# A change to a kernel

A Trainium2 kernel in Tile. Each change is traced through the code before it is run; then its result is given, and at the end why.

## The reference

~~~python
import jax, jax.numpy as jnp
from jax import lax
import numpy as np
D_MODEL = 1024
BATCH = 1
SEQ = 1024
DEPTH = 1
EPS = 1e-6
MLA_HEADS = 8
MLA_NOPE = 64
MLA_ROPE = 32
MLA_VDIM = 64
MLA_Q_RANK = 384
MLA_KV_RANK = 256
MLA_QK = MLA_NOPE + MLA_ROPE
MLA_WIDTH = MLA_HEADS * MLA_VDIM
ROPE_THETA = 10000.0
Q_BLOCK = 128
GLA_HEADS = 4
GLA_DK = D_MODEL // 2
GLA_DV = D_MODEL
GLA_HK = GLA_DK // GLA_HEADS
GLA_HV = GLA_DV // GLA_HEADS
GLA_GATE_RANK = 16
GLA_GATE_NORM = 16.0
GLA_CHUNK = 64
SPLITS = (MLA_Q_RANK, MLA_KV_RANK, MLA_ROPE, MLA_WIDTH,
          GLA_DK, GLA_DK, GLA_DV, GLA_GATE_RANK, GLA_DV,
          D_MODEL, D_MODEL)
D_IN = sum(SPLITS)
kernel_name = 'hybrid_mla_gla_block'
def rmsnorm(x, g):
    xf = x.astype(jnp.float32)
    y = xf * lax.rsqrt(jnp.mean(xf * xf, axis=-1, keepdims=True) + EPS)
    return (y * g.astype(jnp.float32)).astype(x.dtype)
def rope_tables(positions):
    half = MLA_ROPE // 2
    freqs = ROPE_THETA ** (-jnp.arange(half, dtype=jnp.float32) / half)
    ang = positions.astype(jnp.float32)[..., None] * freqs
    return jnp.cos(ang)[:, :, None, :], jnp.sin(ang)[:, :, None, :]
def apply_rope(x, cos, sin):
    half = MLA_ROPE // 2
    x1 = x[..., :half].astype(jnp.float32)
    x2 = x[..., half:].astype(jnp.float32)
    return jnp.concatenate([x1 * cos - x2 * sin, x2 * cos + x1 * sin], axis=-1).astype(x.dtype)
def mla_attention(q, k, v):
    B, S, H, _ = q.shape
    nb = S // Q_BLOCK
    scale = MLA_QK ** -0.5
    qb = q.reshape(B, nb, Q_BLOCK, H, MLA_QK).transpose(1, 0, 2, 3, 4)
    kpos = jnp.arange(S)
    def block(args):
        i, qi = args
        s = jnp.einsum('bqhd,bkhd->bhqk', qi, k, preferred_element_type=jnp.float32) * scale
        qpos = i * Q_BLOCK + jnp.arange(Q_BLOCK)
        s = jnp.where(kpos[None, :] <= qpos[:, None], s, -jnp.inf)
        p = jax.nn.softmax(s, axis=-1)
        return jnp.einsum('bhqk,bkhd->bqhd', p.astype(v.dtype), v)
    o = lax.map(block, (jnp.arange(nb), qb))
    return o.transpose(1, 0, 2, 3, 4).reshape(B, S, H, MLA_VDIM)
def gla_chunked(q, k, v, log_a):
    B, S, H, DK = q.shape
    DV = v.shape[-1]
    C = GLA_CHUNK
    N = S // C
    def chunks(t):
        return t.reshape(B, N, C, H, t.shape[-1]).transpose(1, 0, 3, 2, 4).astype(jnp.float32)
    qc = chunks(q) * (DK ** -0.5)
    kc, vc, gc = chunks(k), chunks(v), chunks(log_a)
    b = jnp.cumsum(gc, axis=3)
    b_last = b[:, :, :, -1:, :]
    q_in = qc * jnp.exp(b)
    k_in = kc * jnp.exp(-b)
    k_st = kc * jnp.exp(b_last - b)
    causal = jnp.tril(jnp.ones((C, C), jnp.float32))
    attn = jnp.einsum('nbhid,nbhjd->nbhij', q_in, k_in) * causal
    o_intra = jnp.einsum('nbhij,nbhjv->nbhiv', attn, vc)
    def step(state, inp):
        q_i, k_i, v_i, dec = inp
        o = jnp.einsum('bhid,bhdv->bhiv', q_i, state)
        state = dec[:, :, 0, :, None] * state + jnp.einsum('bhjd,bhjv->bhdv', k_i, v_i)
        return state, o
    s0 = jnp.zeros((B, H, DK, DV), jnp.float32)
    _, o_inter = lax.scan(step, s0, (q_in, k_st, vc, jnp.exp(b_last)))
    o = o_intra + o_inter
    return o.transpose(1, 0, 3, 2, 4).reshape(B, S, H, DV)
def setup_inputs(seed: int = 0) -> dict:
    key = jax.random.key(seed)
    ks = jax.random.split(key, 20)
    def w(k, shape, fan_in):
        return jax.random.normal(k, shape, jnp.float32) * fan_in ** -0.5
    def gain(k, shape):
        return 1.0 + 0.02 * jax.random.normal(k, shape, jnp.float32)
    x = jax.random.normal(ks[0], (BATCH, SEQ, D_MODEL), jnp.float32)
    positions = (jnp.arange(SEQ, dtype=jnp.int32)[None, :]
                 + jax.random.randint(ks[1], (BATCH, 1), 0, 64, dtype=jnp.int32))
    return {
        'x': x,
        'positions': positions,
        'g_in': gain(ks[2], (DEPTH, D_MODEL)),
        'w_in': w(ks[3], (DEPTH, D_MODEL, D_IN), D_MODEL),
        'g_q': gain(ks[4], (DEPTH, MLA_Q_RANK)),
        'w_uq': w(ks[5], (DEPTH, MLA_Q_RANK, MLA_HEADS * MLA_QK), MLA_Q_RANK),
        'g_kv': gain(ks[6], (DEPTH, MLA_KV_RANK)),
        'w_ukv': w(ks[7], (DEPTH, MLA_KV_RANK, MLA_HEADS * (MLA_NOPE + MLA_VDIM)), MLA_KV_RANK),
        'w_gla_gate': w(ks[8], (DEPTH, GLA_GATE_RANK, GLA_DK), GLA_GATE_RANK),
        'b_gla_gate': 0.01 * jax.random.normal(ks[9], (DEPTH, GLA_DK), jnp.float32),
        'g_gla': gain(ks[10], (DEPTH, GLA_HV)),
        'w_proj_mla': w(ks[11], (DEPTH, MLA_WIDTH, D_MODEL), MLA_WIDTH),
        'w_proj_gla': w(ks[12], (DEPTH, GLA_DV, D_MODEL), GLA_DV),
        'w_out': w(ks[13], (DEPTH, D_MODEL, D_MODEL), D_MODEL),
        'g_final': gain(ks[14], (D_MODEL,)),
    }
def reference(x, positions, g_in, w_in, g_q, w_uq, g_kv, w_ukv, w_gla_gate, b_gla_gate,
              g_gla, w_proj_mla, w_proj_gla, w_out, g_final):
    B, S, _ = x.shape
    cos, sin = rope_tables(positions)
    split_points = [int(p) for p in np.cumsum(SPLITS)[:-1]]
    for l in range(DEPTH):
        h = rmsnorm(x, g_in[l])
        proj = h @ w_in[l]
        (c_q, c_kv, k_r, z_mla, q_g, k_g, v_g, a_lr, z_gla,
         gate_mla, gate_gla) = jnp.split(proj, split_points, axis=-1)
        q = (rmsnorm(c_q, g_q[l]) @ w_uq[l]).reshape(B, S, MLA_HEADS, MLA_QK)
        q = jnp.concatenate([q[..., :MLA_NOPE], apply_rope(q[..., MLA_NOPE:], cos, sin)], axis=-1)
        kv = (rmsnorm(c_kv, g_kv[l]) @ w_ukv[l]).reshape(B, S, MLA_HEADS, MLA_NOPE + MLA_VDIM)
        k_nope, v_mla = kv[..., :MLA_NOPE], kv[..., MLA_NOPE:]
        k_rope = apply_rope(k_r[:, :, None, :], cos, sin)
        k = jnp.concatenate([k_nope, jnp.broadcast_to(k_rope, (B, S, MLA_HEADS, MLA_ROPE))], axis=-1)
        o_mla = mla_attention(q, k, v_mla).reshape(B, S, MLA_WIDTH)
        y_mla = (o_mla * jax.nn.silu(z_mla)) @ w_proj_mla[l]
        log_a = jax.nn.log_sigmoid((a_lr @ w_gla_gate[l] + b_gla_gate[l]).astype(jnp.float32)) / GLA_GATE_NORM
        o_gla = gla_chunked(q_g.reshape(B, S, GLA_HEADS, GLA_HK),
                            k_g.reshape(B, S, GLA_HEADS, GLA_HK),
                            v_g.reshape(B, S, GLA_HEADS, GLA_HV),
                            log_a.reshape(B, S, GLA_HEADS, GLA_HK))
        o_gla = rmsnorm(o_gla, g_gla[l]).astype(x.dtype).reshape(B, S, GLA_DV)
        y_gla = (o_gla * jax.nn.silu(z_gla)) @ w_proj_gla[l]
        merged = jax.nn.sigmoid(gate_mla) * y_mla + jax.nn.sigmoid(gate_gla) * y_gla
        x = x + merged @ w_out[l]
    return rmsnorm(x, g_final)
_drawn_inputs = setup_inputs
def setup_inputs(seed=0):
    import zlib
    import numpy as np
    out = dict(_drawn_inputs(seed))
    spreads = {}
    factors = {'g_in': 4.277,
     'g_q': 8.0,
     'g_kv': 8.0,
     'b_gla_gate': 37.368,
     'g_gla': 30.802,
     'g_final': 8.284}
    for name, (base, spread) in spreads.items():
        noise = np.random.default_rng([zlib.crc32(name.encode()), seed]).standard_normal(out[name].shape)
        drawn = base * np.exp(spread * noise) if base else spread * noise
        out[name] = __import__('jax').numpy.asarray(drawn.astype(out[name].dtype))
    for name, factor in factors.items():
        out[name] = (out[name] * factor).astype(out[name].dtype)
    return out
~~~

## The kernel

This version passes the check below. Parts that the changes do not touch are left out, as marked.

~~~python
from contextlib import ExitStack
import concourse.bass as bass
import concourse.tile as tile
from concourse import mybir
from concourse._compat import with_exitstack
F32 = mybir.dt.float32
F32R = mybir.dt.float32r
BF16 = mybir.dt.bfloat16
I32 = mybir.dt.int32
AF = mybir.ActivationFunctionType
ALU = mybir.AluOpType
PSUM = bass.MemoryType.PSUM
DRAM = bass.MemoryType.DRAM
P = 128
D = 1024
T = 1024
TH = 512
KT = 8
EPS = 1e-6
HEADS = 8
SCALE = 96 ** -0.5
DKS = 128 ** -0.5
NEG = -1e30
V_GIN, V_GQ, V_GKV, V_GGLA, V_B, V_FREQ, V_SGN = 0, 8, 11, 13, 15, 19, 20
NVEC = 22
U_MISC, U_Q, U_K, U_ZG, U_CQ, U_CKV, U_ZM, U_GM, U_GG = 0, 1, 5, 9, 17, 20, 22, 26, 34
NUNIT = 42
INV2PI = 0.15915494309189535
MAGIC = 12582912.0
# ... lines 30 to 32 left out
PI_CLAMP = 3.1415925
HALF_PI = 1.5707963267948966
@with_exitstack
def hybrid_mla_gla_block_kernel(ctx: ExitStack, tc: tile.TileContext, x, xt, pos, vec, gfin, wf, wv, wgate,
                                wuqr, wqk, wuv, wpm, wpg, wo, idn_d, msk_d, rst_d, onh_d, spread_d, out):
    nc = tc.nc
    R = lambda ap: ap.bitcast(F32)
    def pool(name, bufs=1, space=None, stack=ctx, **kw):
        if space is not None:
            kw["space"] = space
        kw["reuse_waits"] = "tile"
        return stack.enter_context(tc.tile_pool(name=name, bufs=bufs, **kw))
    def mk(pl, shape, dt, tag, bufs=None):
        kw = {} if bufs is None else {"bufs": bufs}
        return pl.tile(shape, dt, tag=tag, name=tag, **kw)
    cst = pool("cst")
    wrp = pool("wraw", 3)
    whp = pool("whi", 3)
    wlp = pool("wlo", 2)
    xgp = pool("xg")
    up = pool("u")
    dram = pool("spill", 1, DRAM)
    pj = pool("pj", 3, PSUM)
    state = {"n": 0}
    def load_w(src, shape, lo_engine=None):
        n = shape[0] * shape[1] if len(shape) == 2 else shape[0] * shape[1] * shape[2]
        def view(t):
            f = t[:, 0:n]
            if len(shape) == 2:
                return f.rearrange("p (a b) -> p a b", a=shape[0])
            return f.rearrange("p (a b c) -> p a b c", a=shape[0], b=shape[1])
        raw = mk(wrp, [P, 1024], F32, "wraw")
        nc.sync.dma_start(out=view(raw), in_=src)
        hi = mk(whp, [P, 1024], F32R, "whi")
        nc.scalar.copy(out=hi[:, 0:n], in_=raw[:, 0:n])
        lo = mk(wlp, [P, 1024], F32R, "wlo")
        eng = lo_engine or nc.vector
        eng.tensor_tensor(out=lo[:, 0:n], in0=raw[:, 0:n], in1=R(hi[:, 0:n]), op=ALU.subtract)
        return view(hi), view(lo)
    def mm3(ps, pairs):
        n = len(pairs)
        for i, ((ah, al), (bh, bl)) in enumerate(pairs):
            nc.tensor.matmul(out=ps, lhsT=ah, rhs=bh, start=(i == 0), stop=False)
            nc.tensor.matmul(out=ps, lhsT=ah, rhs=bl, start=False, stop=False)
        for i, ((ah, al), (bh, bl)) in enumerate(pairs):
            nc.tensor.matmul(out=ps, lhsT=al, rhs=bh, start=False, stop=(i == n - 1))
    def split(hi, lo, src, lo_engine=None):
        nc.scalar.copy(out=hi, in_=src)
        (lo_engine or nc.vector).tensor_tensor(out=lo, in0=src, in1=R(hi), op=ALU.subtract)
    vecs = mk(cst, [P, NVEC], F32, "vecs")
    nc.sync.dma_start(out=vecs, in_=vec)
    def vcol(base, i=0):
        return vecs[:, base + i:base + i + 1]
    def load_xg(h):
        xh = mk(xgp, [P, KT, TH], F32R, "xh")
        xl = mk(xgp, [P, KT, TH], F32R, "xl")
# ... lines 89 to 102 left out
    idr = mk(cst, [P, P], F32R, "idr")
# ... lines 104 to 107 left out
    nc.scalar.copy(out=wgs[0:96, :], in_=gates_raw[0:96, 0:512])
# ... lines 109 to 111 left out
    msk = mk(cst, [P, 3, P], F32, "msk")
# ... lines 113 to 115 left out
    onh = mk(cst, [P, 256], F32R, "onh")
    nc.vector.tensor_copy(out=onh, in_=onh_raw[:, 0:256])
    spr_raw = mk(wrp, [P, 1024], F32, "wraw")
    nc.sync.dma_start(out=spr_raw[0:16, 0:512], in_=spread_d)
    spr = mk(cst, [16, 4, P], F32R, "spr")
    nc.vector.tensor_copy(out=spr, in_=spr_raw[0:16, 0:512].rearrange("p (a b) -> p a b", a=4))
    onec = mk(cst, [P, 1], F32, "onec")
    nc.vector.memset(onec, 1.0)
    one2 = mk(cst, [P, 2], F32, "one2")
    nc.vector.memset(one2, 1.0)
    hpi = mk(cst, [P, 1], F32, "hpi")
    nc.vector.memset(hpi, HALF_PI)
    mhalf = mk(cst, [P, 8], F32, "mhalf")
    nc.vector.memset(mhalf, -0.5)
    ggh = mk(cst, [P, 2], F32, "ggh")
    nc.vector.tensor_scalar(out=ggh, in0=vecs[:, V_GGLA:V_GGLA + 2], scalar1=0.5, scalar2=None, op0=ALU.mult)
    junk = mk(cst, [P, D], BF16, "junk")
    gst = [mk(cst, [P, 256], F32, f"gst{g}") for g in range(4)]
    ugd = dram.tile([8, P, TH], F32, tag="ugd", name="ugd")
    gtd = dram.tile([16, P, TH], F32, tag="gtd", name="gtd")
    vsp = dram.tile([P, 4, HEADS, P], F32R, tag="vsp", name="vsp")
    ksp = dram.tile([HEADS, 64, 2, TH], F32R, tag="ksp", name="ksp")
    def rsqrt_cols(dst, ssq, inv_n):
        n = ssq.shape[-1]
        ms = mk(up, [P, n], F32, f"ms{n}", bufs=2)
        nc.vector.tensor_scalar(out=ms, in0=ssq, scalar1=inv_n, scalar2=EPS, op0=ALU.mult, op1=ALU.add)
        nc.gpsimd.tensor_tensor(out=dst, in0=ms, in1=mhalf[:, 0:n], op=ALU.pow)
    def bcast_row(cols, dst):
        ps = mk(pj, [P, TH], F32, "pj")
        for t in range(4):
            nc.tensor.matmul(out=ps[:, t * P:(t + 1) * P], lhsT=cols[:, t:t + 1].broadcast_to([P, P]), rhs=idn,
                             start=True, stop=True)
        nc.scalar.copy(out=dst, in_=ps)
    for h in range(2):
        ssq = mk(up, [P, 4], F32, "ssq")
        for t in range(4):
            xr = mk(wrp, [P, 1024], F32, "wraw")
            nc.sync.dma_start(out=xr, in_=x[h, t])
            nc.scalar.activation(junk, xr, AF.Square, accum_out=ssq[:, t:t + 1])
        rcol = mk(up, [P, 4], F32, "rcol")
        rsqrt_cols(rcol, ssq, 1.0 / D)
        rbc = mk(up, [P, TH], F32, "rbc")
        bcast_row(rcol, rbc)
        xh, xl = xg.pop(h) if h in xg else load_xg(h)
        def proj(w, nk=KT):
            wh, wl = w
            ps = mk(pj, [P, TH], F32, "pj")
            mm3(ps, [((wh[:, k, :], wl[:, k, :]), (xh[:, k, :], xl[:, k, :])) for k in range(nk)])
            return ps
        def silu2(ps, dst, tmp_pool):
            zr = mk(tmp_pool, [P, TH], F32, "zr")
            nc.vector.tensor_tensor(out=zr, in0=ps, in1=rbc, op=ALU.mult)
            th = mk(tmp_pool, [P, TH], F32, "th")
            nc.scalar.activation(th, zr, AF.Tanh, scale=0.5)
            nc.vector.scalar_tensor_tensor(out=dst, in0=th, scalar=onec, in1=zr, op0=ALU.add, op1=ALU.mult)
        def gate(i, tmp_pool):
            ps = proj(load_w(wf[U_GM + i], (8, 128)))
            zr = mk(tmp_pool, [P, TH], F32, "zr")
            nc.vector.tensor_tensor(out=zr, in0=ps, in1=rbc, op=ALU.mult)
            th = mk(tmp_pool, [P, TH], F32, "th")
            nc.scalar.activation(th, zr, AF.Tanh, scale=0.5)
            nc.sync.dma_start(out=gtd[i], in_=th)
        krr = mk(up, [P, TH], F32, "krr")
        with ExitStack() as gs:
# ... lines 180 to 189 left out
            S = []
# ... lines 191 to 204 left out
            for g in range(4):
# ... lines 206 to 274 left out
                oraw = mk(gp2, [P, 4, 256], F32, "oraw")
                oss = mk(gp2, [P, 4], F32, "oss")
                for cp in range(2):
                    ups = mk(gps, [P, 2, 256], F32, "ups")
                    ops = mk(gps, [P, 2, 256], F32, "ops", bufs=2)
                    for a in range(2):
                        c = 2 * cp + a
                        cs = slice(c * P, (c + 1) * P)
                        if not (h == 1 and c == 3):
                            mm3(ups[:, a, :], [((kth[:, cs], ktl[:, cs]), (vh[:, c, :], vl[:, c, :]))])
                        prs = [((ath[:, c, :], atl[:, c, :]), (vh[:, c, :], vl[:, c, :]))]
                        if sh is not None:
                            prs.append(((qh[:, cs], ql[:, cs]), (sh, sl)))
                        mm3(ops[:, a, :], prs)
                        nc.scalar.copy(out=oraw[:, c, :], in_=ops[:, a, :])
                        nc.scalar.activation(junk[:, 0:256], oraw[:, c, :], AF.Square, accum_out=oss[:, c:c + 1])
                        if h == 1 and c == 3:
                            continue
                        sm = mk(gp2, [P, 256], F32, "sm")
                        if st is None:
                            nc.vector.tensor_copy(out=sm, in_=ups[:, a, :])
                        else:
                            nc.vector.tensor_tensor(out=sm, in0=ups[:, a, :], in1=st, op=ALU.add)
                        if c == 3:
                            nc.vector.tensor_scalar(out=gst[g], in0=sm, scalar1=dec[:, 4:5], scalar2=None, op0=ALU.mult)
                        else:
                            st = mk(gp2, [P, 256], F32, "st")
                            nc.vector.tensor_scalar(out=st, in0=sm, scalar1=dec[:, c + 1:c + 2], scalar2=None,
                                                    op0=ALU.mult)
                            sh = mk(gp2, [P, 256], F32R, "sh")
# ... lines 305 to 324 left out
        um = mk(up, [P, 4, TH], F32, "um")
        with ExitStack() as as_:
# ... lines 327 to 346 left out
            nc.scalar.activation(cn, tn, AF.Sin, scale=-1.0, bias=hpi)
            def latent(u0, n, gbase, width, tag):
                raws = mk(pp, [P, 3, TH], F32, "craw")
                sq = mk(pp, [P, TH], F32, "csq")
# ... lines 351 to 373 left out
                hi = mk(ap, [P, n, TH], F32R, "chi" + tag)
                lo = mk(ap, [P, n, TH], F32R, "clo" + tag)
                for i in range(n):
                    nc.vector.scalar_tensor_tensor(out=raws[:, i, :], in0=raws[:, i, :], scalar=vcol(gbase, i), in1=fb,
                                                   op0=ALU.mult, op1=ALU.mult)
                    split(hi[:, i, :], lo[:, i, :], raws[:, i, :], nc.gpsimd)
                return hi, lo
            kvh, kvl = latent(U_CKV, 2, V_GKV, 256, "k")
            qqh, qql = latent(U_CQ, 3, V_GQ, 384, "q")
            def rotate(raw, rows):
                sw = mk(pp, [P, TH], F32, "sw")
                nc.vector.stream_shuffle(out=sw[rows], in_=raw[rows], mask=[(i + 16) % 32 for i in range(32)])
                nc.gpsimd.tensor_tensor(out=sw[rows], in0=sw[rows], in1=sn[rows], op=ALU.mult)
                nc.vector.tensor_tensor(out=raw[rows], in0=raw[rows], in1=cn[rows], op=ALU.mult)
                nc.vector.tensor_tensor(out=raw[rows], in0=raw[rows], in1=sw[rows], op=ALU.add)
            kb = [mk(ap, [P, 2, T], F32R, f"kb{i}") for i in range(2)]
            rotate(krr, slice(96, 128))
            krs = mk(pp, [P, 2, TH], F32R, "krs")
            split(krs[96:128, 0, :], krs[96:128, 1, :], krr[96:128])
            tks = slice(h * TH, (h + 1) * TH)
            for i in range(2):
                nc.scalar.copy(out=kb[i][64:96, :, tks], in_=R(krs[96:128]))
                if h == 1:
                    nc.gpsimd.dma_start(out=kb[i][64:96, :, 0:TH], in_=krsp)
                nc.vector.tensor_copy(out=kb[i][96:98, 0, 0:nk * P], in_=onec[96:98].broadcast_to([2, nk * P]))
            if h == 0:
                krsp = dram.tile([32, 2, TH], F32R, tag="krsp", name="krsp")
                nc.gpsimd.dma_start(out=krsp, in_=krs[96:128])
            w = load_w(wuqr, (2, 3, 128))
            qr = mk(ap, [P, 2, 2, TH], F32R, "qr")
            for j in range(2):
                ps = mk(pj, [P, TH], F32, "pj")
                mm3(ps, [((w[0][:, j, k, :], w[1][:, j, k, :]), (qqh[:, k, :], qql[:, k, :])) for k in range(3)])
                qrr = mk(pp, [P, TH], F32, "qrr")
                nc.scalar.copy(out=qrr, in_=ps)
                rotate(qrr, slice(0, P))
                split(qr[:, j, 0, :], qr[:, j, 1, :], qrr)
            vm = mk(ap, [P, 4, HEADS, P], F32R, "vm")
            w = load_w(wuv, (2, 512))
            for t in range(4):
                ts_ = slice(t * P, (t + 1) * P)
                ps = mk(pj, [P, TH], F32, "pj")
                mm3(ps, [((kvh[:, k, ts_], kvl[:, k, ts_]), (w[0][:, k, :], w[1][:, k, :])) for k in range(2)])
                pv = ps.rearrange("p (a b) -> p a b", a=HEADS)
                nc.scalar.copy(out=vm[:, t, :, 0:64], in_=pv)
                nc.vector.tensor_tensor(out=vm[:, t, :, 64:128], in0=pv, in1=R(vm[:, t, :, 0:64]), op=ALU.subtract)
            if h == 0:
                nc.gpsimd.dma_start(out=vsp, in_=vm)
            ps_.close()
            lp = pool("loop", 1, stack=as_)
            ap2 = pool("att2", 2, stack=as_)
            ap3 = pool("att3", 3, stack=as_)
            rs = mk(aps_, [P, TH], F32, "rs")
            for j in range(4):
                w = load_w(wqk[j], (5, 128))
                qps = mk(pj, [P, TH], F32, "pj")
                mm3(qps, [((w[0][:, k, :], w[1][:, k, :]), (qqh[:, k, :], qql[:, k, :])) for k in range(3)])
                kps = mk(pj, [P, TH], F32, "pj")
                mm3(kps, [((w[0][:, 3 + k, :], w[1][:, 3 + k, :]), (kvh[:, k, :], kvl[:, k, :])) for k in range(2)])
                if h == 1:
                    vo = mk(ap2, [P, 4, 2, P], F32R, "vo")
                    nc.gpsimd.dma_start(out=vo, in_=vsp[:, :, 2 * j:2 * j + 2, :])
                for e in range(2):
                    hd = 2 * j + e
                    es = slice(64 * e, 64 * e + 64)
                    kk = kb[e]
                    nc.scalar.copy(out=kk[0:64, 0, tks], in_=kps[es])
                    nc.vector.tensor_tensor(out=kk[0:64, 1, tks], in0=kps[es], in1=R(kk[0:64, 0, tks]), op=ALU.subtract)
                    if h == 0:
                        nc.gpsimd.dma_start(out=ksp[hd], in_=kk[0:64, :, 0:TH])
                    else:
                        nc.gpsimd.dma_start(out=kk[0:64, :, 0:TH], in_=ksp[hd])
                    qt = mk(ap2, [P, 2, TH], F32R, "qt")
                    nc.scalar.copy(out=qt[0:64, 0, :], in_=qps[es])
                    nc.vector.tensor_tensor(out=qt[0:64, 1, :], in0=qps[es], in1=R(qt[0:64, 0, :]), op=ALU.subtract)
                    rr = slice(32 * (hd % 4), 32 * (hd % 4) + 32)
                    nc.gpsimd.tensor_copy(out=qt[64:96], in_=R(qr[rr, hd // 4]))
                    mx = mk(ap2, [P, 4, 2], F32, "mx")
                    for t in range(4):
                        parts = []
                        if h == 1:
                            parts.append((0, TH))
                        parts.append((h * TH, (t + 1) * P))
                        for b, (k0, n) in enumerate(parts):
                            ps = mk(aps_, [P, TH], F32, "sc", bufs=3)
                            nc.tensor.matmul(out=ps[:, 0:n], lhsT=qt[0:96, 0, t * P:(t + 1) * P],
                                             rhs=kk[0:96, 0, k0:k0 + n], start=True, stop=True)
                            if b == len(parts) - 1:
                                nc.vector.tensor_tensor(out=ps[:, n - P:n], in0=ps[:, n - P:n], in1=msk[:, 1, :],
                                                        op=ALU.add)
                            nc.vector.reduce_max(mx[:, t, b:b + 1], ps[:, 0:n], axis=mybir.AxisListType.X)
                    if h == 1:
                        m1 = mk(ap2, [P, 4, 1], F32, "m1")
                        nc.vector.tensor_tensor(out=m1, in0=mx[:, :, 0:1], in1=mx[:, :, 1:2], op=ALU.max)
                    else:
                        m1 = mx[:, :, 0:1]
                    mt = mk(ap2, [P, 4, 2], F32R, "mt")
                    nc.vector.tensor_scalar(out=mt[:, :, 0:1], in0=m1, scalar1=-1.0, scalar2=None, op0=ALU.mult)
                    nc.vector.scalar_tensor_tensor(out=mt[:, :, 1:2], in0=m1, scalar=-1.0, in1=R(mt[:, :, 0:1]),
                                                   op0=ALU.mult, op1=ALU.subtract)
                    ps = mk(aps_, [P, TH], F32, "sc", bufs=3)
                    for t in range(4):
                        nc.tensor.matmul(out=ps[0:2, t * P:(t + 1) * P], lhsT=mt[:, t, :], rhs=idr, start=True, stop=True)
                    nc.scalar.copy(out=qt[96:98, 0, :], in_=ps[0:2])
                    ov = mk(aps_, [P, TH], F32, "ov")
                    acc = mk(ap2, [P, TH], F32, "acc")
                    for kt in range(nk):
                        q0 = max(kt - 4 * h, 0) * P
                        n = TH - q0
                        ks = slice(kt * P, (kt + 1) * P)
                        ps = mk(aps_, [P, TH], F32, "sc", bufs=3)
                        nc.tensor.matmul(out=ps[:, 0:n], lhsT=kk[0:98, 0, ks], rhs=qt[0:98, 0, q0:TH], start=True, stop=False)
                        nc.tensor.matmul(out=ps[:, 0:n], lhsT=kk[0:96, 0, ks], rhs=qt[0:96, 1, q0:TH], start=False, stop=False)
                        nc.tensor.matmul(out=ps[:, 0:n], lhsT=kk[0:96, 1, ks], rhs=qt[0:96, 0, q0:TH], start=False, stop=True)
                        if kt >= 4 * h:
                            nc.vector.tensor_tensor(out=ps[:, 0:P], in0=ps[:, 0:P], in1=msk[:, 2, :], op=ALU.add)
                        p = acc if kt == 0 else mk(ap3, [P, TH], F32, "p")
                        nc.scalar.activation(p[:, 0:n], ps[:, 0:n], AF.Exp, scale=SCALE)
                        ph = mk(ap3, [P, TH], F32R, "ph")
                        pl = mk(ap3, [P, TH], F32R, "pl")
                        nc.scalar.copy(out=ph[:, 0:n], in_=p[:, 0:n])
                        nc.vector.tensor_tensor(out=pl[:, 0:n], in0=p[:, 0:n], in1=R(ph[:, 0:n]), op=ALU.subtract)
                        if kt > 0:
                            nc.gpsimd.tensor_tensor(out=acc[:, q0:TH], in0=acc[:, q0:TH], in1=p[:, 0:n], op=ALU.add)
                        vv = vm[:, kt - 4 * h, hd, :] if kt >= 4 * h else vo[:, kt, e, :]
                        nc.tensor.matmul(out=ov[:, q0:TH], lhsT=vv, rhs=ph[:, 0:n], start=(kt == 0), stop=False)
                        nc.tensor.matmul(out=ov[:, q0:TH], lhsT=vv, rhs=pl[:, 0:n], start=False, stop=(kt == nk - 1))
                    ah = mk(lp, [P, 2, TH], F32R, "ah")
                    split(ah[:, 0, :], ah[:, 1, :], acc)
                    oh = onh[:, 126 - 2 * hd:254 - 2 * hd]
                    nc.tensor.matmul(out=rs, lhsT=oh, rhs=ah[:, 0, :], start=(hd == 0), stop=False)
                    nc.tensor.matmul(out=rs, lhsT=oh, rhs=ah[:, 1, :], start=False, stop=(hd == 7))
                    ot = mk(lp, [64, TH], F32, "ot")
                    nc.scalar.copy(out=ot, in_=ov[64:128])
                    nc.vector.tensor_tensor(out=um[es, j, :], in0=ov[0:64], in1=ot, op=ALU.add)
                    gate(2 * hd, lp)
                    gate(2 * hd + 1, lp)
                zps = proj(load_w(wf[U_ZM + j], (8, 128)))
                sz = mk(lp, [P, TH], F32, "sz")
                silu2(zps, sz, lp)
                nc.gpsimd.tensor_tensor(out=um[:, j, :], in0=um[:, j, :], in1=sz, op=ALU.mult)
            ri = mk(lp, [64, TH], F32, "ot")[0:16]
            nc.vector.reciprocal(out=ri, in_=rs[0:16])
            rih = mk(lp, [P, 2, TH], F32R, "ah")[0:16]
            split(rih[:, 0, :], rih[:, 1, :], ri)
            for j in range(4):
                ps = mk(pj, [P, TH], F32, "pj")
                nc.tensor.matmul(out=ps, lhsT=spr[:, j, :], rhs=rih[:, 0, :], start=True, stop=False)
                nc.tensor.matmul(out=ps, lhsT=spr[:, j, :], rhs=rih[:, 1, :], start=False, stop=True)
                nc.vector.tensor_tensor(out=um[:, j, :], in0=um[:, j, :], in1=ps, op=ALU.mult)
        with ExitStack() as fs:
            fp = pool("fin", 1, stack=fs)
            fp2 = pool("fin2", 2, stack=fs)
            fps = pool("finps", 5, PSUM, stack=fs)
            gh = mk(fp, [P, 8, TH], F32R, "gh")
            gl = mk(fp, [P, 8, TH], F32R, "gl")
            mhh = mk(fp, [P, 4, TH], F32R, "mhh")
# ... lines 531 to 562 left out
            for n in range(2):
                ns = slice(n * TH, (n + 1) * TH)
                ps = [mk(fps, [P, TH], F32, "y") for _ in range(4)]
                for kp in range(4):
                    w = load_w(wo[n, kp], (2, 512))
                    for t in range(4):
                        ts_ = slice(t * P, (t + 1) * P)
                        for i in range(2):
                            k = 2 * kp + i
                            nc.tensor.matmul(out=ps[t], lhsT=zh[:, k, ts_], rhs=w[0][:, i, :], start=(k == 0), stop=False)
                            nc.tensor.matmul(out=ps[t], lhsT=zh[:, k, ts_], rhs=w[1][:, i, :], start=False, stop=False)
                            nc.tensor.matmul(out=ps[t], lhsT=zl[:, k, ts_], rhs=w[0][:, i, :], start=False, stop=(k == 7))
                for t in range(4):
                    nc.vector.scalar_tensor_tensor(out=xo[t][:, ns], in0=ps[t], scalar=0.5, in1=xo[t][:, ns],
                                                   op0=ALU.mult, op1=ALU.add)
            for t in range(4):
                fsq = mk(fp2, [P, 1], F32, "fsq")
                nc.scalar.activation(junk, xo[t], AF.Square, accum_out=fsq)
                fr = mk(fp2, [P, 1], F32, "fr")
                rsqrt_cols(fr, fsq, 1.0 / D)
                nc.vector.scalar_tensor_tensor(out=xo[t], in0=xo[t], scalar=fr, in1=gf, op0=ALU.mult, op1=ALU.mult)
                nc.sync.dma_start(out=out[h, t], in_=xo[t])
_OUTS = [((1, T, D), "float32")]
_FREQ = [1.0, 0.5623413324356079, 0.3162277638912201, 0.17782793939113617, 0.10000000149011612, 0.05623413249850273,
# ... lines 587 to 589 left out
def _layout(x, positions, g_in, w_in, g_q, w_uq, g_kv, w_ukv, w_gla_gate, b_gla_gate, g_gla, w_proj_mla, w_proj_gla,
# ... lines 591 to 596 left out
    w = w_in[0]
    def tiles(m, nk):
        return m.reshape(nk, 128, -1, 128).transpose(2, 1, 0, 3)
    misc = np.zeros((D, 128), w.dtype)
# ... lines 601 to 603 left out
    wf = np.concatenate([tiles(misc, 8), tiles(w[:, 1184:1696], 8), tiles(w[:, 1696:2208], 8), tiles(w[:, 3248:4272], 8),
                         tiles(w[:, 0:384], 8), tiles(w[:, 384:640], 8), tiles(w[:, 672:1184], 8),
                         tiles(w[:, 4272:5296], 8), tiles(w[:, 5296:6320], 8)])
# ... lines 607 to 626 left out
    vec[:, V_FREQ] = np.tile(np.array(_FREQ, f), 8)
# ... lines 628 to 630 left out
    msk = np.zeros((128, 3, 128), f)
# ... lines 632 to 636 left out
    onh = np.zeros((128, 256), f)
# ... lines 638 to 645 left out
def _build(arrays):
    import concourse.bacc as _bacc
    nc = _bacc.Bacc("TRN2", target_bir_lowering=False, num_devices=1)
    args = []
    for n, a in enumerate(arrays):
        args.append(nc.dram_tensor(f"in_{n}_dram", a.shape, mybir.dt.from_np(a.dtype), kind="ExternalInput").ap())
    o = nc.dram_tensor("out_0_dram", (1, T, D), F32, kind="ExternalOutput").ap()
    args.append(o.rearrange("o (h t p) d -> (o h) t p d", h=2, t=4))
    with tile.TileContext(nc, schedule_with_timeline_sim=True) as tc:
        hybrid_mla_gla_block_kernel(tc, *args)
    return nc
def kernel(**inputs):
    from concourse.bass_utils import run_bass_kernel_spmd as _run
    arrays = _layout(**inputs)
    nc = _build(arrays)
    r = _run(nc, [{f"in_{n}_dram": a for n, a in enumerate(arrays)}], core_ids=[0])
    return r.results[0]["out_0_dram"]
~~~

## The check

Each version is built for the chip and then run in the instruction-level simulator with its race detector on. The run must end, and the outputs must be finite and agree with the reference within bounds. A version can fail by a data race, a semaphore race, a deadlock, NaN or inf, wrong values, a read of memory that it has not written, or a refusal by the build. The simulator fills memory that was never written with NaN and refuses most reads of bytes that still belong to an earlier tile. Tile gives a tile its slot at its first write; tiles of one tag take their slots in the order in which the code first writes them, while other ready work may be reordered; a deadlock over slots is found when the kernel is built.

## Change 1, to the kernel above

~~~diff
--- before.py
+++ after.py
@@ -16,6 +16,8 @@
 T = 1024
 TH = 512
 KT = 8
+NPJ = 2
+NSC = 4
 EPS = 1e-6
 HEADS = 8
 SCALE = 96 ** -0.5
@@ -52,7 +54,7 @@
     xgp = pool("xg")
     up = pool("u")
     dram = pool("spill", 1, DRAM)
-    pj = pool("pj", 3, PSUM)
+    pj = pool("pj", NPJ, PSUM)
     state = {"n": 0}
     def load_w(src, shape, lo_engine=None):
         n = shape[0] * shape[1] if len(shape) == 2 else shape[0] * shape[1] * shape[2]
@@ -129,7 +131,7 @@
     nc.vector.memset(mhalf, -0.5)
     ggh = mk(cst, [P, 2], F32, "ggh")
     nc.vector.tensor_scalar(out=ggh, in0=vecs[:, V_GGLA:V_GGLA + 2], scalar1=0.5, scalar2=None, op0=ALU.mult)
-    junk = mk(cst, [P, D], BF16, "junk")
+    junk = mk(cst, [P, 256], BF16, "junk")
     gst = [mk(cst, [P, 256], F32, f"gst{g}") for g in range(4)]
     ugd = dram.tile([8, P, TH], F32, tag="ugd", name="ugd")
     gtd = dram.tile([16, P, TH], F32, tag="gtd", name="gtd")
@@ -151,7 +153,7 @@
         for t in range(4):
             xr = mk(wrp, [P, 1024], F32, "wraw")
             nc.sync.dma_start(out=xr, in_=x[h, t])
-            nc.scalar.activation(junk, xr, AF.Square, accum_out=ssq[:, t:t + 1])
+            nc.scalar.activation(xr, xr, AF.Square, accum_out=ssq[:, t:t + 1])
         rcol = mk(up, [P, 4], F32, "rcol")
         rsqrt_cols(rcol, ssq, 1.0 / D)
         rbc = mk(up, [P, TH], F32, "rbc")
@@ -287,7 +289,7 @@
                             prs.append(((qh[:, cs], ql[:, cs]), (sh, sl)))
                         mm3(ops[:, a, :], prs)
                         nc.scalar.copy(out=oraw[:, c, :], in_=ops[:, a, :])
-                        nc.scalar.activation(junk[:, 0:256], oraw[:, c, :], AF.Square, accum_out=oss[:, c:c + 1])
+                        nc.scalar.activation(junk, oraw[:, c, :], AF.Square, accum_out=oss[:, c:c + 1])
                         if h == 1 and c == 3:
                             continue
                         sm = mk(gp2, [P, 256], F32, "sm")
@@ -386,16 +388,17 @@
                 nc.gpsimd.tensor_tensor(out=sw[rows], in0=sw[rows], in1=sn[rows], op=ALU.mult)
                 nc.vector.tensor_tensor(out=raw[rows], in0=raw[rows], in1=cn[rows], op=ALU.mult)
                 nc.vector.tensor_tensor(out=raw[rows], in0=raw[rows], in1=sw[rows], op=ALU.add)
-            kb = [mk(ap, [P, 2, T], F32R, f"kb{i}") for i in range(2)]
+            kb = [mk(ap, [P, 2, TH], F32R, f"kb{i}") for i in range(3)]
+            ko = [mk(ap, [P, 2, TH], F32R, f"ko{i}") for i in range(2)] if h == 1 else []
             rotate(krr, slice(96, 128))
             krs = mk(pp, [P, 2, TH], F32R, "krs")
             split(krs[96:128, 0, :], krs[96:128, 1, :], krr[96:128])
-            tks = slice(h * TH, (h + 1) * TH)
-            for i in range(2):
-                nc.scalar.copy(out=kb[i][64:96, :, tks], in_=R(krs[96:128]))
-                if h == 1:
-                    nc.gpsimd.dma_start(out=kb[i][64:96, :, 0:TH], in_=krsp)
-                nc.vector.tensor_copy(out=kb[i][96:98, 0, 0:nk * P], in_=onec[96:98].broadcast_to([2, nk * P]))
+            for k_ in kb:
+                nc.scalar.copy(out=k_[64:96], in_=R(krs[96:128]))
+            for k_ in ko:
+                nc.gpsimd.dma_start(out=k_[64:96], in_=krsp)
+            for k_ in kb + ko:
+                nc.vector.tensor_copy(out=k_[96:98, 0, :], in_=onec[96:98].broadcast_to([2, TH]))
             if h == 0:
                 krsp = dram.tile([32, 2, TH], F32R, tag="krsp", name="krsp")
                 nc.gpsimd.dma_start(out=krsp, in_=krs[96:128])
@@ -424,94 +427,114 @@
             ap2 = pool("att2", 2, stack=as_)
             ap3 = pool("att3", 3, stack=as_)
             rs = mk(aps_, [P, TH], F32, "rs")
-            for j in range(4):
+            ctxs = {}
+            def head_inputs(j):
                 w = load_w(wqk[j], (5, 128))
                 qps = mk(pj, [P, TH], F32, "pj")
                 mm3(qps, [((w[0][:, k, :], w[1][:, k, :]), (qqh[:, k, :], qql[:, k, :])) for k in range(3)])
                 kps = mk(pj, [P, TH], F32, "pj")
                 mm3(kps, [((w[0][:, 3 + k, :], w[1][:, 3 + k, :]), (kvh[:, k, :], kvl[:, k, :])) for k in range(2)])
+                vo = None
                 if h == 1:
                     vo = mk(ap2, [P, 4, 2, P], F32R, "vo")
                     nc.gpsimd.dma_start(out=vo, in_=vsp[:, :, 2 * j:2 * j + 2, :])
                 for e in range(2):
                     hd = 2 * j + e
                     es = slice(64 * e, 64 * e + 64)
-                    kk = kb[e]
-                    nc.scalar.copy(out=kk[0:64, 0, tks], in_=kps[es])
-                    nc.vector.tensor_tensor(out=kk[0:64, 1, tks], in0=kps[es], in1=R(kk[0:64, 0, tks]), op=ALU.subtract)
+                    kn = kb[hd % 3]
+                    nc.scalar.copy(out=kn[0:64, 0, :], in_=kps[es])
+                    nc.vector.tensor_tensor(out=kn[0:64, 1, :], in0=kps[es], in1=R(kn[0:64, 0, :]), op=ALU.subtract)
                     if h == 0:
-                        nc.gpsimd.dma_start(out=ksp[hd], in_=kk[0:64, :, 0:TH])
-                    else:
-                        nc.gpsimd.dma_start(out=kk[0:64, :, 0:TH], in_=ksp[hd])
-                    qt = mk(ap2, [P, 2, TH], F32R, "qt")
+                        nc.gpsimd.dma_start(out=ksp[hd], in_=kn[0:64])
+                    kk = (kn,)
+                    qt = mk(ap3, [P, 2, TH], F32R, "qt")
                     nc.scalar.copy(out=qt[0:64, 0, :], in_=qps[es])
                     nc.vector.tensor_tensor(out=qt[0:64, 1, :], in0=qps[es], in1=R(qt[0:64, 0, :]), op=ALU.subtract)
                     rr = slice(32 * (hd % 4), 32 * (hd % 4) + 32)
-                    nc.gpsimd.tensor_copy(out=qt[64:96], in_=R(qr[rr, hd // 4]))
-                    mx = mk(ap2, [P, 4, 2], F32, "mx")
-                    for t in range(4):
-                        parts = []
-                        if h == 1:
-                            parts.append((0, TH))
-                        parts.append((h * TH, (t + 1) * P))
-                        for b, (k0, n) in enumerate(parts):
-                            ps = mk(aps_, [P, TH], F32, "sc", bufs=3)
-                            nc.tensor.matmul(out=ps[:, 0:n], lhsT=qt[0:96, 0, t * P:(t + 1) * P],
-                                             rhs=kk[0:96, 0, k0:k0 + n], start=True, stop=True)
-                            if b == len(parts) - 1:
-                                nc.vector.tensor_tensor(out=ps[:, n - P:n], in0=ps[:, n - P:n], in1=msk[:, 1, :],
-                                                        op=ALU.add)
-                            nc.vector.reduce_max(mx[:, t, b:b + 1], ps[:, 0:n], axis=mybir.AxisListType.X)
-                    if h == 1:
-                        m1 = mk(ap2, [P, 4, 1], F32, "m1")
-                        nc.vector.tensor_tensor(out=m1, in0=mx[:, :, 0:1], in1=mx[:, :, 1:2], op=ALU.max)
-                    else:
-                        m1 = mx[:, :, 0:1]
-                    mt = mk(ap2, [P, 4, 2], F32R, "mt")
-                    nc.vector.tensor_scalar(out=mt[:, :, 0:1], in0=m1, scalar1=-1.0, scalar2=None, op0=ALU.mult)
-                    nc.vector.scalar_tensor_tensor(out=mt[:, :, 1:2], in0=m1, scalar=-1.0, in1=R(mt[:, :, 0:1]),
-                                                   op0=ALU.mult, op1=ALU.subtract)
-                    ps = mk(aps_, [P, TH], F32, "sc", bufs=3)
-                    for t in range(4):
-                        nc.tensor.matmul(out=ps[0:2, t * P:(t + 1) * P], lhsT=mt[:, t, :], rhs=idr, start=True, stop=True)
-                    nc.scalar.copy(out=qt[96:98, 0, :], in_=ps[0:2])
-                    ov = mk(aps_, [P, TH], F32, "ov")
-                    acc = mk(ap2, [P, TH], F32, "acc")
-                    for kt in range(nk):
-                        q0 = max(kt - 4 * h, 0) * P
-                        n = TH - q0
-                        ks = slice(kt * P, (kt + 1) * P)
-                        ps = mk(aps_, [P, TH], F32, "sc", bufs=3)
-                        nc.tensor.matmul(out=ps[:, 0:n], lhsT=kk[0:98, 0, ks], rhs=qt[0:98, 0, q0:TH], start=True, stop=False)
-                        nc.tensor.matmul(out=ps[:, 0:n], lhsT=kk[0:96, 0, ks], rhs=qt[0:96, 1, q0:TH], start=False, stop=False)
-                        nc.tensor.matmul(out=ps[:, 0:n], lhsT=kk[0:96, 1, ks], rhs=qt[0:96, 0, q0:TH], start=False, stop=True)
-                        if kt >= 4 * h:
-                            nc.vector.tensor_tensor(out=ps[:, 0:P], in0=ps[:, 0:P], in1=msk[:, 2, :], op=ALU.add)
-                        p = acc if kt == 0 else mk(ap3, [P, TH], F32, "p")
-                        nc.scalar.activation(p[:, 0:n], ps[:, 0:n], AF.Exp, scale=SCALE)
-                        ph = mk(ap3, [P, TH], F32R, "ph")
-                        pl = mk(ap3, [P, TH], F32R, "pl")
-                        nc.scalar.copy(out=ph[:, 0:n], in_=p[:, 0:n])
-                        nc.vector.tensor_tensor(out=pl[:, 0:n], in0=p[:, 0:n], in1=R(ph[:, 0:n]), op=ALU.subtract)
-                        if kt > 0:
-                            nc.gpsimd.tensor_tensor(out=acc[:, q0:TH], in0=acc[:, q0:TH], in1=p[:, 0:n], op=ALU.add)
-                        vv = vm[:, kt - 4 * h, hd, :] if kt >= 4 * h else vo[:, kt, e, :]
-                        nc.tensor.matmul(out=ov[:, q0:TH], lhsT=vv, rhs=ph[:, 0:n], start=(kt == 0), stop=False)
-                        nc.tensor.matmul(out=ov[:, q0:TH], lhsT=vv, rhs=pl[:, 0:n], start=False, stop=(kt == nk - 1))
-                    ah = mk(lp, [P, 2, TH], F32R, "ah")
-                    split(ah[:, 0, :], ah[:, 1, :], acc)
-                    oh = onh[:, 126 - 2 * hd:254 - 2 * hd]
-                    nc.tensor.matmul(out=rs, lhsT=oh, rhs=ah[:, 0, :], start=(hd == 0), stop=False)
-                    nc.tensor.matmul(out=rs, lhsT=oh, rhs=ah[:, 1, :], start=False, stop=(hd == 7))
-                    ot = mk(lp, [64, TH], F32, "ot")
-                    nc.scalar.copy(out=ot, in_=ov[64:128])
-                    nc.vector.tensor_tensor(out=um[es, j, :], in0=ov[0:64], in1=ot, op=ALU.add)
-                    gate(2 * hd, lp)
-                    gate(2 * hd + 1, lp)
-                zps = proj(load_w(wf[U_ZM + j], (8, 128)))
-                sz = mk(lp, [P, TH], F32, "sz")
-                silu2(zps, sz, lp)
-                nc.gpsimd.tensor_tensor(out=um[:, j, :], in0=um[:, j, :], in1=sz, op=ALU.mult)
+                    nc.scalar.copy(out=qt[64:96], in_=R(qr[rr, hd // 4]))
+                    ctxs[hd] = (kk, qt, vo)
+            def row_max(hd):
+                kk, qt, vo = ctxs[hd]
+                if h == 1:
+                    nc.gpsimd.dma_start(out=ko[hd % 2][0:64], in_=ksp[hd])
+                    kk = (ko[hd % 2],) + kk
+                    ctxs[hd] = (kk, qt, vo)
+                mx = mk(ap2, [P, 4, 2], F32, "mx")
+                for t in range(4):
+                    parts = [TH] * h + [(t + 1) * P]
+                    for b, n in enumerate(parts):
+                        ps = mk(aps_, [P, TH], F32, "sc", bufs=NSC)
+                        nc.tensor.matmul(out=ps[:, 0:n], lhsT=qt[0:96, 0, t * P:(t + 1) * P],
+                                         rhs=kk[b][0:96, 0, 0:n], start=True, stop=True)
+                        if b == len(parts) - 1:
+                            nc.vector.tensor_tensor(out=ps[:, n - P:n], in0=ps[:, n - P:n], in1=msk[:, 1, :],
+                                                    op=ALU.add)
+                        nc.vector.reduce_max(mx[:, t, b:b + 1], ps[:, 0:n], axis=mybir.AxisListType.X)
+                if h == 1:
+                    m1 = mk(ap2, [P, 4, 1], F32, "m1")
+                    nc.vector.tensor_tensor(out=m1, in0=mx[:, :, 0:1], in1=mx[:, :, 1:2], op=ALU.max)
+                else:
+                    m1 = mx[:, :, 0:1]
+                mt = mk(ap2, [P, 4, 2], F32R, "mt")
+                nc.vector.tensor_scalar(out=mt[:, :, 0:1], in0=m1, scalar1=-1.0, scalar2=None, op0=ALU.mult)
+                nc.vector.scalar_tensor_tensor(out=mt[:, :, 1:2], in0=m1, scalar=-1.0, in1=R(mt[:, :, 0:1]),
+                                               op0=ALU.mult, op1=ALU.subtract)
+                ps = mk(aps_, [P, TH], F32, "sc", bufs=NSC)
+                for t in range(4):
+                    nc.tensor.matmul(out=ps[0:2, t * P:(t + 1) * P], lhsT=mt[:, t, :], rhs=idr, start=True, stop=True)
+                nc.scalar.copy(out=qt[96:98, 0, :], in_=ps[0:2])
+            def weighted(hd):
+                kk, qt, vo = ctxs[hd]
+                j, e = hd // 2, hd % 2
+                es = slice(64 * e, 64 * e + 64)
+                ov = mk(aps_, [P, TH], F32, "ov")
+                acc = mk(ap2, [P, TH], F32, "acc")
+                for kt in range(nk):
+                    q0 = max(kt - 4 * h, 0) * P
+                    n = TH - q0
+                    kc = kk[kt // 4]
+                    ks = slice(kt % 4 * P, (kt % 4 + 1) * P)
+                    ps = mk(aps_, [P, TH], F32, "sc", bufs=NSC)
+                    nc.tensor.matmul(out=ps[:, 0:n], lhsT=kc[0:98, 0, ks], rhs=qt[0:98, 0, q0:TH], start=True, stop=False)
+                    nc.tensor.matmul(out=ps[:, 0:n], lhsT=kc[0:96, 0, ks], rhs=qt[0:96, 1, q0:TH], start=False, stop=False)
+                    nc.tensor.matmul(out=ps[:, 0:n], lhsT=kc[0:96, 1, ks], rhs=qt[0:96, 0, q0:TH], start=False, stop=True)
+                    if kt >= 4 * h:
+                        nc.vector.tensor_tensor(out=ps[:, 0:P], in0=ps[:, 0:P], in1=msk[:, 2, :], op=ALU.add)
+                    p = acc if kt == 0 else mk(ap2, [P, TH], F32, "p")
+                    nc.scalar.activation(p[:, 0:n], ps[:, 0:n], AF.Exp, scale=SCALE)
+                    ph = mk(ap3, [P, TH], F32R, "ph")
+                    pl = mk(ap3, [P, TH], F32R, "pl")
+                    nc.scalar.copy(out=ph[:, 0:n], in_=p[:, 0:n])
+                    nc.vector.tensor_tensor(out=pl[:, 0:n], in0=p[:, 0:n], in1=R(ph[:, 0:n]), op=ALU.subtract)
+                    if kt > 0:
+                        nc.gpsimd.tensor_tensor(out=acc[:, q0:TH], in0=acc[:, q0:TH], in1=p[:, 0:n], op=ALU.add)
+                    vv = vm[:, kt - 4 * h, hd, :] if kt >= 4 * h else vo[:, kt, e, :]
+                    nc.tensor.matmul(out=ov[:, q0:TH], lhsT=vv, rhs=ph[:, 0:n], start=(kt == 0), stop=False)
+                    nc.tensor.matmul(out=ov[:, q0:TH], lhsT=vv, rhs=pl[:, 0:n], start=False, stop=(kt == nk - 1))
+                ah = mk(lp, [P, 2, TH], F32R, "ah")
+                split(ah[:, 0, :], ah[:, 1, :], acc)
+                oh = onh[:, 126 - 2 * hd:254 - 2 * hd]
+                nc.tensor.matmul(out=rs, lhsT=oh, rhs=ah[:, 0, :], start=(hd == 0), stop=False)
+                nc.tensor.matmul(out=rs, lhsT=oh, rhs=ah[:, 1, :], start=False, stop=(hd == 7))
+                ot = mk(lp, [64, TH], F32, "ot")
+                nc.scalar.copy(out=ot, in_=ov[64:128])
+                nc.vector.tensor_tensor(out=um[es, j, :], in0=ov[0:64], in1=ot, op=ALU.add)
+            head_inputs(0)
+            row_max(0)
+            for hd in range(HEADS):
+                if hd + 1 < HEADS:
+                    if hd % 2 == 1:
+                        head_inputs(hd // 2 + 1)
+                    row_max(hd + 1)
+                weighted(hd)
+                gate(2 * hd, lp)
+                gate(2 * hd + 1, lp)
+                if hd % 2 == 1:
+                    j = hd // 2
+                    zps = proj(load_w(wf[U_ZM + j], (8, 128)))
+                    sz = mk(lp, [P, TH], F32, "sz")
+                    silu2(zps, sz, lp)
+                    nc.gpsimd.tensor_tensor(out=um[:, j, :], in0=um[:, j, :], in1=sz, op=ALU.mult)
             ri = mk(lp, [64, TH], F32, "ot")[0:16]
             nc.vector.reciprocal(out=ri, in_=rs[0:16])
             rih = mk(lp, [P, 2, TH], F32R, "ah")[0:16]
@@ -577,7 +600,8 @@
                                                    op0=ALU.mult, op1=ALU.add)
             for t in range(4):
                 fsq = mk(fp2, [P, 1], F32, "fsq")
-                nc.scalar.activation(junk, xo[t], AF.Square, accum_out=fsq)
+                jk = mk(fp, [P, D], BF16, "jk")
+                nc.scalar.activation(jk, xo[t], AF.Square, accum_out=fsq)
                 fr = mk(fp2, [P, 1], F32, "fr")
                 rsqrt_cols(fr, fsq, 1.0 / D)
                 nc.vector.scalar_tensor_tensor(out=xo[t], in0=xo[t], scalar=fr, in1=gf, op0=ALU.mult, op1=ALU.mult)
~~~

### Trace

**Step 1. Hunks in order.**
- H1: constants `NPJ = 2`, `NSC = 4`.
- H2: PSUM pool `pj` goes from 3 to 2 slots.
- H3: `junk` shrinks from [P,1024] to [P,256] BF16.
- H4: the x sum of squares writes its squares in place over `xr` (tag wraw).
- H5: the GLA Square uses whole `junk` instead of `junk[:, 0:256]`.
- H6: `kb` becomes three [P,2,512] tiles; h=1 adds `ko0`, `ko1`; rows 64:98 are filled for each.
- H7: the head loop becomes `head_inputs`, `row_max`, `weighted`, with `row_max(hd + 1)` before `weighted(hd)`. `qt` moves to ap3 (3 slots), `p` to ap2 (2 slots), `sc` takes 4 slots, and the rope copy of q moves from gpsimd to scalar.
- H8: the final Square writes a new `jk` tile in `fp`.

**Step 2. PSUM banks.** Attention before: pj 3, `rs` 1, `sc` 3, `ov` 1, total 8. After: 2 + 1 + 4 + 1 = 8. Final phase: 5 `y` + 2 = 7. The GLA phase loses one bank. Every printed `sc` request carries `bufs=NSC`; lines of `latent` are left out and are not guessed at.

**Step 3. Does a printed place hold three pj tiles?** `head_inputs` holds `qps` and `kps` together: two. The next pj tile is a gate's or `zps`, written after the e=1 reads of both in code order. `proj`, `bcast_row`, `gate` and the `spr` loop hold one each. GLA projections and the merged projections are partly left out. Among the printed lines two slots suffice.

**Step 4. Square in place.** `nc.scalar.activation(xr, xr, AF.Square, accum_out=...)` reads and writes equal addresses in one streaming pass, F32 both ways. No later line reads `xr`: the projections use xh, xl. `junk` at [P,256] matches `oraw[:, c, :]` of 256 columns. `jk` is [P,1024] against `xo[t]`; it is write-only, one slot, reused on one engine. Legal shapes.

**Step 5. kb rotation.** `kn = kb[hd % 3]`. First trips: `head_inputs(0)` writes kb0, kb1. At hd=0: `row_max(1)`, `weighted(0)`. At hd=1: `head_inputs(1)` writes kb2 (head 2) and kb0 (head 3); the last reader of kb0 is `weighted(0)`, already emitted. `weighted(1)` then reads kb1, untouched.
Middle, hd=3: heads 4 and 5 take kb1 and kb2; `weighted(1)` and `weighted(2)` are emitted; head 3 is in kb0 and survives.
Last, hd=5: heads 6 and 7 take kb0 and kb1; `weighted(3)` and `weighted(4)` are done; head 5 sits in kb2. No live key is overwritten, and the tile access history gives the waits for these writes.

**Step 6. qt slots.** Three slots in ap3. qt0, qt1, then qt2 takes the third; qt3 waits for qt0, last read by `weighted(0)`. At hd=3, qt4 waits for qt1 and qt5 for qt2, whose readers came earlier. At most three are live. Could `head_inputs(1)` started early hold both pj slots and lock? It waits on `weighted(0)`, which uses `sc`, `ov` and `rs` and no pj. Gates 0 and 1 write their pj tiles before `qps` in code order. No cycle.

**Step 7. vo and ko.** `vo` for j=1 takes slot 1 while `weighted(1)` still needs j=0. For j=2, at hd=3, slot 0 was last read by `weighted(1)`. `ctxs` keeps the handle for each head. For ko, `row_max(hd + 1)` writes `ko[(hd + 1) % 2]`, last read by `weighted(hd - 1)`; at hd=6 it writes ko1 for head 7, last read by `weighted(5)`. `weighted(6)` reads ko0. Correct parity.

**Step 8. Key indices.** h=0: `kk = (kn,)`, parts [128..512], b=0. h=1: kk = (ko, kn), parts [512, (t+1)·128]; b=0 is the old half, b=1 the new, as before. In `weighted` at h=1, kt=3 gives ko columns 384:512; kt=4 gives kn columns 0:128, q0=0; kt=7 gives kn columns 384:512, q0=384. The mask condition is unchanged.

**Step 9. Is each byte written before its read?** Rows 0:64 of kn, both halves: `scalar.copy` and the subtract. Rows 64:96: `k_[64:96]` from `krs[96:128]`, [32,2,512] both sides. Rows 96:98, index 0: ones. The only 98-row read uses index 0. ko rows 0:64 come from `ksp[hd]`, stored in h=0 from `kn[0:64]`, [64,2,512]; rows 64:96 from `krsp`. qt rows 96:98 at index 0 come from `ps[0:2]` in `row_max`, before `weighted`; index 1 is read over 0:96 only. Everything is covered.

**Step 10. The moved copy.** `nc.scalar.copy(out=qt[64:96], in_=R(qr[rr, hd // 4]))` has SBUF operands, starts at 0/32/64/96 and 64, 32 rows each, shape [32,2,512]. ScalarE reads and writes SBUF; values already rounded to F32R round to themselves. A ScalarE copy from 96:128 to 64:96 also occurs for `krs`.

**Step 11. Accumulation groups.** `rs` owns a bank; start at hd=0, stop at hd=7, order kept. `ov` is one slot: `weighted` calls are serial and both halves are read before the next. Interleaved `row_max` matmuls go to other banks, so their start flags do not clear these bits; the Trainium skill's PSUM page limits that clearing to the bank and quadrants written. `p` with two slots has readers exp, ph, pl and acc add, all within one trip.

**Step 12. SBUF.** Delta at h=1: kb+ko 20480 against 16384 is +4096; qt +4096; p −2048; junk −1536; net +4608. Printed bytes at the peak:
- cst about 12432, assuming one 512-byte identity beside `idr` and 2048 for `wgs`
- weights 12288+12288+8192 = 32768; xg 32768
- up about 12352
- ap: 8192+12288+12288+8192+8192+16384 = 65536
- lp 12288; ap2 8192+4096+4096+160 = 16544; ap3 12288+6144+6144 = 24576

Sum 209264. The usable size is about 208 KiB = 212992, so about 3.7 KB remains for unprinted constants such as reset masks. It fits on printed lines, but closely. The `pp` tiles are freed by `ps_.close()` before lp, ap2 and ap3 open. In the final phase `jk` adds 2048 less the 1536 from `junk`, net 512.

**Step 13. Weighing.** No race, stale read or wrong index was found. The riskiest new access is head 3 writing kb0 at hd=1, closed by `weighted(0)` preceding `head_inputs(hd // 2 + 1)`. Remaining risks are the SBUF total and a left-out place that holds three pj tiles; neither is shown. The forecast is a pass, with a space refusal the likeliest failure.

Verdict before the run: it passes the check (chance of passing: 80 in 100).

### Result

The version passed the check.

## Why change 1 passed

A near version produced NaN or inf:

~~~text
NonfiniteError: dt.float32@sc_2565_set:[[512, 128], [1, 512]]_acted has 3 nonfinite elements, 0.00457763671875%
~~~

From that version to this one (the hunks that bear on the fault; 4 others are left out):

~~~diff
--- before.py
+++ after.py
@@ -389,14 +389,15 @@
                 nc.vector.tensor_tensor(out=raw[rows], in0=raw[rows], in1=cn[rows], op=ALU.mult)
                 nc.vector.tensor_tensor(out=raw[rows], in0=raw[rows], in1=sw[rows], op=ALU.add)
-            kb = [mk(ap, [P, 2, T], F32R, f"kb{i}") for i in range(2)]
+            kb = [mk(ap, [P, 2, TH], F32R, f"kb{i}") for i in range(3)]
+            ko = [mk(ap, [P, 2, TH], F32R, f"ko{i}") for i in range(2)] if h == 1 else []
             rotate(krr, slice(96, 128))
             krs = mk(pp, [P, 2, TH], F32R, "krs")
             split(krs[96:128, 0, :], krs[96:128, 1, :], krr[96:128])
-            tks = slice(h * TH, (h + 1) * TH)
-            for i in range(2):
-                nc.scalar.copy(out=kb[i][64:96, :, tks], in_=R(krs[96:128]))
-                if h == 1:
-                    nc.gpsimd.dma_start(out=kb[i][64:96, :, 0:TH], in_=krsp)
-                nc.vector.tensor_copy(out=kb[i][96:98, 0, 0:nk * P], in_=onec[96:98].broadcast_to([2, nk * P]))
+            for k_ in kb:
+                nc.scalar.copy(out=k_[64:96], in_=R(krs[96:128]))
+            for k_ in ko:
+                nc.gpsimd.dma_start(out=k_[64:96], in_=krsp)
+            for k_ in kb + ko:
+                nc.vector.tensor_copy(out=k_[96:98, 0, :], in_=onec[96:98].broadcast_to([2, TH]))
             if h == 0:
                 krsp = dram.tile([32, 2, TH], F32R, tag="krsp", name="krsp")
@@ -441,12 +442,11 @@
                     hd = 2 * j + e
                     es = slice(64 * e, 64 * e + 64)
-                    kk = kb[e]
-                    nc.scalar.copy(out=kk[0:64, 0, tks], in_=kps[es])
-                    nc.vector.tensor_tensor(out=kk[0:64, 1, tks], in0=kps[es], in1=R(kk[0:64, 0, tks]), op=ALU.subtract)
+                    kn = kb[hd % 3]
+                    nc.scalar.copy(out=kn[0:64, 0, :], in_=kps[es])
+                    nc.vector.tensor_tensor(out=kn[0:64, 1, :], in0=kps[es], in1=R(kn[0:64, 0, :]), op=ALU.subtract)
                     if h == 0:
-                        nc.gpsimd.dma_start(out=ksp[hd], in_=kk[0:64, :, 0:TH])
-                    else:
-                        nc.gpsimd.dma_start(out=kk[0:64, :, 0:TH], in_=ksp[hd])
-                    qt = mk(ap2, [P, 2, TH], F32R, "qt")
+                        nc.gpsimd.dma_start(out=ksp[hd], in_=kn[0:64])
+                    kk = (kn,)
+                    qt = mk(ap3, [P, 2, TH], F32R, "qt")
                     nc.scalar.copy(out=qt[0:64, 0, :], in_=qps[es])
                     nc.vector.tensor_tensor(out=qt[0:64, 1, :], in0=qps[es], in1=R(qt[0:64, 0, :]), op=ALU.subtract)
@@ -456,14 +456,15 @@
             def row_max(hd):
                 kk, qt, vo = ctxs[hd]
+                if h == 1:
+                    nc.gpsimd.dma_start(out=ko[hd % 2][0:64], in_=ksp[hd])
+                    kk = (ko[hd % 2],) + kk
+                    ctxs[hd] = (kk, qt, vo)
                 mx = mk(ap2, [P, 4, 2], F32, "mx")
                 for t in range(4):
-                    parts = []
-                    if h == 1:
-                        parts.append((0, TH))
-                    parts.append((h * TH, (t + 1) * P))
-                    for b, (k0, n) in enumerate(parts):
+                    parts = [TH] * h + [(t + 1) * P]
+                    for b, n in enumerate(parts):
                         ps = mk(aps_, [P, TH], F32, "sc", bufs=NSC)
                         nc.tensor.matmul(out=ps[:, 0:n], lhsT=qt[0:96, 0, t * P:(t + 1) * P],
-                                         rhs=kk[0:96, 0, k0:k0 + n], start=True, stop=True)
+                                         rhs=kk[b][0:96, 0, 0:n], start=True, stop=True)
                         if b == len(parts) - 1:
                             nc.vector.tensor_tensor(out=ps[:, n - P:n], in0=ps[:, n - P:n], in1=msk[:, 1, :],
@@ -492,12 +493,13 @@
                     q0 = max(kt - 4 * h, 0) * P
                     n = TH - q0
-                    ks = slice(kt * P, (kt + 1) * P)
+                    kc = kk[kt // 4]
+                    ks = slice(kt % 4 * P, (kt % 4 + 1) * P)
                     ps = mk(aps_, [P, TH], F32, "sc", bufs=NSC)
-                    nc.tensor.matmul(out=ps[:, 0:n], lhsT=kk[0:98, 0, ks], rhs=qt[0:98, 0, q0:TH], start=True, stop=False)
-                    nc.tensor.matmul(out=ps[:, 0:n], lhsT=kk[0:96, 0, ks], rhs=qt[0:96, 1, q0:TH], start=False, stop=False)
-                    nc.tensor.matmul(out=ps[:, 0:n], lhsT=kk[0:96, 1, ks], rhs=qt[0:96, 0, q0:TH], start=False, stop=True)
+                    nc.tensor.matmul(out=ps[:, 0:n], lhsT=kc[0:98, 0, ks], rhs=qt[0:98, 0, q0:TH], start=True, stop=False)
+                    nc.tensor.matmul(out=ps[:, 0:n], lhsT=kc[0:96, 0, ks], rhs=qt[0:96, 1, q0:TH], start=False, stop=False)
+                    nc.tensor.matmul(out=ps[:, 0:n], lhsT=kc[0:96, 1, ks], rhs=qt[0:96, 0, q0:TH], start=False, stop=True)
                     if kt >= 4 * h:
                         nc.vector.tensor_tensor(out=ps[:, 0:P], in0=ps[:, 0:P], in1=msk[:, 2, :], op=ALU.add)
-                    p = acc if kt == 0 else mk(ap3, [P, TH], F32, "p")
+                    p = acc if kt == 0 else mk(ap2, [P, TH], F32, "p")
                     nc.scalar.activation(p[:, 0:n], ps[:, 0:n], AF.Exp, scale=SCALE)
                     ph = mk(ap3, [P, TH], F32R, "ph")
~~~

The easiest place to break is hd=1: `head_inputs(hd // 2 + 1)` writes the keys of heads 2 and 3 before `weighted(hd)` reads those of head 1. `kn = kb[hd % 3]` with three tiles sends head 2 to kb2 and head 3 to kb0, so kb1 still holds head 1. At hd=3 and hd=5 the surviving tile is kb0 and kb2 in turn.

The near version had the same early `head_inputs` but `kk = kb[e]` over two tiles. There head 3 overwrote `kb[1]`, so `weighted(1)` paired head 1's queries and stored maximum with head 3's keys. The maximum no longer bounds those scores, so `AF.Exp` can overflow. The message fits: 3 of 128·512 = 65536 elements of an `sc` tile, 0.0046 %, are nonfinite. It names no head, so this pair is likely, not proven.

The deciding rule comes from the code: a tile made once and rewritten by hand has only the last value written in code order. Dependency tracking orders that overwrite and gives later readers the new value; it keeps no old copy. A slot request such as `qt` makes the new tile wait for a free slot instead. In h=1 the old half is kept apart by `ko[hd % 2]`, loaded in `row_max`. The passing kernel before the change finished each head before writing the next one's keys.

On a chip. No chip run of this version is shown, and a pass in the simulator leaves that open.

The trace in hindsight. The forecast was right. Step 5 decided it: it ran `kb[hd % 3]` at hd=1, 3 and 5 and found heads 1, 3 and 5 intact. Step 7 did the same for `ko`.

Step 11 is false in "`p` with two slots has readers exp, ph, pl and acc add": `nc.scalar.activation(p[:, 0:n], ...)` writes `p`, leaving three readers. Its conclusion stands.

The sum in step 12 recounts to 209264 bytes, about 3,600 below about 212,800, but rested on an assumed identity and `wgs` size and on left-out lines for `ps_`. Steps 2 and 3 rested on left-out lines of `latent`, the GLA part and the merged projections. The pass settles that the build found space and no slot deadlock with `NPJ = 2`.

To carry over. When a loop is pipelined so that the next pair's inputs are written before the current head's last read, list for each hand-indexed tile which heads are live at that write. Tiles made once and rewritten need a copy for each head live at that write, since ordering the overwrite does not preserve the old value.
